# A change to a kernel

A Trainium2 kernel in Tile. Each change is traced through the code before it is run; then its result is given, and at the end why.

## The inputs

From the reference program:

~~~python
D_MODEL = 1024
BATCH = 1
SEQ = 256
DEPTH = 1
CTX_LEN = 256
GRID_W = 64
POOL_WINDOWS = (2, 4, 8, 16)
POOL_GROUPS = len(POOL_WINDOWS)
POOL_GROUP_DIM = 128
POOL_WIDTH = POOL_GROUPS * POOL_GROUP_DIM
GLA_HEADS = 4
GLA_DK = D_MODEL // 2
GLA_DV = D_MODEL
GLA_HK = GLA_DK // GLA_HEADS
GLA_HV = GLA_DV // GLA_HEADS
GLA_GATE_RANK = 16
GLA_GATE_NORMALIZER = 16.0
GLA_CHUNK = 64
N_BRANCHES = 2
IN_WIDTHS = (POOL_WIDTH, GLA_DK, GLA_DK, GLA_DV, GLA_DV, N_BRANCHES * D_MODEL, 2 * GLA_GATE_RANK)
IN_SPLITS = tuple(int(s) for s in np.cumsum(IN_WIDTHS)[:-1])
D_IN = int(sum(IN_WIDTHS))
N_GROUPS = 4
EXPERTS_PER_GROUP = 8
N_EXPERTS = N_GROUPS * EXPERTS_PER_GROUP
TOP_K_IN_GROUP = 2
D_EXPERT = D_MODEL // 2
MOD_CHUNKS = 6
EPS = 1e-6
DEPTH_2 = 2
CHUNK = 64
RMS_EPS = 1e-6
DN_WIDTH = D_MODEL // 2
DN_DHEAD = 128
DN_HEADS = DN_WIDTH // DN_DHEAD
DN_CONV = 4
SA_WIDTH = D_MODEL // 4
SA_DHEAD = 64
SA_HEADS = SA_WIDTH // SA_DHEAD
SA_DKV = SA_DHEAD
IDX_HEADS = 4
def setup_inputs(seed=0):
    out = dict(first_inputs(seed))
    for name, value in second_inputs(seed + 1).items():
        if name != "x":
            out[name + "_2"] = value
    return out
def setup_inputs(seed=0):
    import zlib
    import numpy as np
    out = dict(_drawn_inputs(seed))
    spreads = {}
    factors = {'router_grp_b': 8.0,
     'router_exp_b': 4.342,
     'hg_lb_2': 8.0,
     'hg_norm_2': 10.397,
     'gla_onorm_g': 2.914,
     'dn_norm_2': 5.892,
     'g_ffn_post_2': 3.044}
    for name, (base, spread) in spreads.items():
        noise = np.random.default_rng([zlib.crc32(name.encode()), seed]).standard_normal(out[name].shape)
        drawn = base * np.exp(spread * noise) if base else spread * noise
        out[name] = jnp.asarray(drawn.astype(out[name].dtype))
    for name, factor in factors.items():
        out[name] = (out[name] * factor).astype(out[name].dtype)
    return out
~~~

## The kernel

This version passes the check below. Parts that the changes do not touch are left out, as marked.

~~~python
import contextlib
import itertools
import numpy as _np
import concourse.bass as bass
import concourse.tile as tile
from concourse import mybir
F32 = mybir.dt.float32
F32R = mybir.dt.float32r
BF16 = mybir.dt.bfloat16
I32 = mybir.dt.int32
AF = mybir.ActivationFunctionType
OP = mybir.AluOpType
AX = mybir.AxisListType
P = 128
S = 256
D = 1024
KJ = D // P
# ... lines 18 to 22 left out
def _consts():
# ... lines 24 to 27 left out
    c["ident"] = (a == b)
    c["tri"] = same & (a <= b)
    c["ones"] = _np.ones((P, P))
# ... lines 31 to 33 left out
    for w, name in zip((2, 4, 8, 16), ("band0", "band1", "band2", "band3")):
        t = _np.arange(64)
        lo, hi = _np.clip(t - w // 2, 0, 64), _np.clip(t + w // 2, 0, 64)
        s = _np.arange(64)[:, None]
        m = ((s >= lo[None]) & (s < hi[None])) / (hi - lo)[None].astype(_np.float32) - _np.eye(64)
# ... lines 39 to 53 left out
class K:
# ... lines 55 to 60 left out
    def c(self, name):
        k = _CI[name]
        t, k = ((self.cst, k) if k < N_CONST1 else (self.cstb, k - N_CONST1) if k < N_CONST2
                else (self.cst2, k - N_CONST2))
        return t[:, k * P:(k + 1) * P]
    def wtile(self):
        return self.wst.tile([P, 2048], F32, name="w", tag="w")
    def slot(self, tag):
# ... lines 69 to 72 left out
        return self.wtile() if tag == "w" else self.t8("w8", tag) if tag in self.n8 else self.mw(tag)
    def load(self, dst, src):
        return self.nc.sync.dma_start(dst, src)
# ... lines 76 to 79 left out
    def bk(self, user="dense"):
        return self.bank(next(self.rings[user]))
# ... lines 82 to 92 left out
    def rsq(self, v, scale=1.0, tag=""):
        V, pool = self.nc.vector, self.sml
        n = v.shape[-1]
        k2 = -_np.sign(scale) * (abs(scale) / 2) ** (1 / 3)
# ... lines 97 to 99 left out
        V.tensor_scalar(t.bitcast(I32), v.bitcast(I32), 1, None, op0=OP.logical_shift_right)
# ... lines 101 to 117 left out
    def sums(self, x, tag):
# ... lines 119 to 122 left out
        self.nc.vector.tensor_scalar(v, ss[:, 0:1], ss[:, 1:2], D * EPS, op0=OP.add, op1=OP.add)
        return v
    normed0, first = None, []
    def diag(self, r, first=None):
        dg = self.sml.tile([P, P], F32, name="dg", tag="dg", bufs=2)
        ins = self.nc.vector.tensor_scalar(dg, self.c("ident"), r, None, op0=OP.mult).ins
# ... lines 129 to 132 left out
    def split(self, hi, lo, src):
        self.nc.scalar.copy(hi, src)
        with self.tc.issue_after(self.normed0) if self.normed0 else contextlib.nullcontext():
            self.nc.vector.tensor_sub(lo, src, hi.bitcast(F32))
    def hl(self, shape):
        hi = self.spl.tile([P, 1024], F32R, name="whi", tag="whi")
        lo = self.spl.tile([P, 1024], F32R, name="wlo", tag="wlo")
        n = shape[0] * shape[1]
        return [t[:, :n].rearrange("p (j c) -> p j c", j=shape[0]) for t in (hi, lo)]
    def mm(self, out, l, r, start=True, stop=True):
        return self.nc.tensor.matmul(out, l, r, start=start, stop=stop, skip_group_check=True)
# ... lines 144 to 147 left out
    def dense(self, view, pieces, X, evac, tokens=False, blocks=((0, P), (P, P)), apart=False, slot="w"):
# ... lines 149 to 152 left out
        for c0, n in pieces:
            self.load(w[:, :, o:o + n], view[:, :, c0:c0 + n])
            o += n
        if not isinstance(X, list):
            X = [X]
        accs = [self.bk() for _ in X]
        def mms(a, xh, xl, hi, lo, j0):
            for n in range(2):
                for j in range(4):
                    k = j0 + j
                    first, last = k == 0 and n == 0, k == kj - 1
                    if tokens:
                        ts = slice(n * P, (n + 1) * P)
                        self.mm3(a[:, n * S:n * S + width], xh[:, k, ts], xl[:, k, ts], hi[:, j, :], lo[:, j, :],
                                 first, last)
                    else:
                        s0, m = blocks[n]
                        self.mm3(a[:m, n * S:(n + 1) * S], hi[:, j, s0:s0 + m], lo[:, j, s0:s0 + m],
                                 xh[:, k, :], xl[:, k, :], first, last)
        parts = []
        for j0 in range(0, kj, 4):
            hi, lo = self.hl((4, width))
            self.split(hi, lo, w[:, j0:j0 + 4, :])
            if apart:
                parts.append((hi, lo, j0))
            else:
                for a, (xh, xl) in zip(accs, X):
                    mms(a, xh, xl, hi, lo, j0)
# ... lines 181 to 185 left out
    def build(self):
        tc, nc = self.tc, self.nc
        with (tc.tile_pool(name="const", bufs=1) as self.cp,
# ... lines 189 to 191 left out
              tc.tile_pool(name="ps", bufs=1, space=bass.MemoryType.PSUM) as self.psA):
            self.cst = self.cp.tile([P, N_CONST1 * P], F32, name="cst")
            self.x = self.cp.tile([P, 2, D], F32, name="x")
# ... lines 195 to 198 left out
            else:
                self.load(self.cst, self.i["consts"][:, :N_CONST1 * P])
                self.load(self.x, self.i["x"][0].rearrange("(t p) d -> p t d", t=2))
                self.ring(pre=(0, 1, 2, 3))
                with tc.tile_pool(name="v2t", bufs=1) as tp:
# ... lines 204 to 208 left out
            else:
# ... lines 210 to 213 left out
                self.load(self.out[0].rearrange("(t p) d -> p t d", t=2), self.x)
    n8 = dict(C=2, X=2, V=2, K=1, S=1)
    order1 = ("g3 h0 ga v3 start pb v2 h1 u1 v0 g0 v1 u0 m lr1 q1 k0 g2 g1 lr0 k1 h2 h3 la end q0").split()
    x_at, apart1 = 1, True
    emit1 = ("m m lr0 m lr1 q1 m v0 v1 k0 m q0 la g0 m m g1 h0 k1 v2 h1 m v3 m m m m u0 g3 m ga0 ga1 m g2 ga2 ga3 "
             "u1 h2 pb2 m h3 pb1 pb3 ga4 ga5 ga6 pb0 m ga7").split()
# ... lines 220 to 223 left out
    def block1(self):
        tc = self.tc
        with (tc.tile_pool(name="p8", bufs=1) as self.p8,
              tc.tile_pool(name="b1c", bufs=1) as self.b1p):
            self.ring(dense=(0, 1, 2), h0=(3, 4), h1=(5, 6), la=(3, 4, 5, 6), mod=(7,), out=(3, 4, 5, 6), pre=(0, 1, 2))
            with tc.tile_pool(name="g1", bufs=1) as self.gp:
# ... lines 230 to 234 left out
                    self.moe()
    def mod_tile(self, ci, j, ps, w, sm_):
        wv = self.i["w_mod"][0].rearrange("(p j) c -> p j c", j=KJ)
        self.load(w, wv[:, j, ci * 2048:(ci + 1) * 2048])
        for g in range(4):
            self.mm(ps[32 * g:32 * g + 32, :], sm_[:, j, :], w[:, g * 512:(g + 1) * 512], j == 0, j == KJ - 1)
    def mod_cols(self, msb):
        ps = self.bk("pre")
        out = ps[:, :32].rearrange("p (j n w) -> p j n w", n=2, w=2)
        cols = self.c("ident").rearrange("k (n h r) -> k h n r", n=2, h=2)
        for j in range(KJ):
# ... lines 246 to 265 stand in the diff
        T = lambda name, shape, dt=F32, tag=None, bufs=1: gp.tile([P, *shape], dt, name=name, tag=tag or name, bufs=bufs)
        h3 = lambda t: t.rearrange("p (j t) -> p j t", t=S)
        L = lambda k: self.level(k, self.order1)
        with L("start"):
            cT, n1g, mb = T("cT", (2, KJ)), T("n1g", (KJ,)), T("mb", (2, KJ))
            ld = nc.scalar.dma_start
            ld(cT[:, 0, :], i["c"][0].rearrange("(p j) -> p j", j=KJ))
            ld(cT[:, 1, :], i["c_ctx"].rearrange("(p j) -> p j", j=KJ))
# ... lines 274 to 280 stand in the diff
            V.memset(wl, 0.0)
            sm_, sg_ = T("sm_", (KJ, 32)), T("sg_", (2, KJ))
            V.memset(sm_, 0.0)
            wv = i["w_in"][0].rearrange("(p j) c -> p j c", j=KJ)
            self.table = nc.scalar.preload_act_table_set("natural_log_exp_and_others").ins
            with self.tc.issue_after(self.table):
                nc.scalar.activation(sg_, cT, AF.Exp, scale=-1.0)
            ld = nc.gpsimd.dma_start
            ld(n1g, i["norm1_g"][0].rearrange("(p j) -> p j", j=KJ))
            ld(mb, i["b_mod"][0, :2 * D].rearrange("(w p j) -> p w j", p=P, j=KJ))
            for d in range(2):
                ld(wl[:, :, 32 * d:32 * d + 16], wv[:, :, 5632 + 16 * d:5648 + 16 * d])
            ld(rows[0:4, :], i["gla_ab_f"][0].rearrange("(r c) -> r c", c=P))
            ld(rows[4:8, :], i["gla_ab_b"][0].rearrange("(r c) -> r c", c=P))
            ld(rows[8:12, :], i["pool_scale"][0].rearrange("(r c) -> r c", c=P))
            a2 = gp.tile([48, 512], F32, name="a2")
# ... lines 297 to 300 left out
            V.tensor_tensor(sm_[:, :, 0:2].rearrange("p j w -> p w j"), cT, sg_, op=OP.mult)
            psm = self.bk("mod")
            for j in range(KJ):
                self.mod_tile(0, j, psm, self.slot("XXCCKwwX"[j]), sm_)
                if j == self.x_at:
                    self.load(self.x, i["x"][0].rearrange("(t p) d -> p t d", t=2))
            self.m1 = T("m1", (512,))
            nc.gpsimd.memset(self.m1, 1.0)
            for z in (0, 256, 320, 384, 448):
                nc.gpsimd.memset(self.m1[:, z:z + 1], 0.0)
            nT = []
            for x in (ctx, self.x):
                o = h3(self.t8("nT", "V"))
                for t in range(2):
                    dg = self.diag(self.rsq(self.sums(x[:, t, :], ""), D ** 0.5))
                    for j0 in (0, 4):
                        ps = self.bk("pre")
                        for j in range(4):
                            self.mm(ps[:, j * P:(j + 1) * P],
# ... lines 320 to 326 stand in the diff
            onc = T("onc", (KJ,))
            for q in range(4):
                gq(onc[32 * q:32 * q + 32, :], i["gla_onorm_g"][0].rearrange("(p j) -> p j", j=KJ))
            self.cstb = bp.tile([P, (N_CONST2 - N_CONST1) * P], F32, name="cstb")
            gq(self.cstb, i["consts"][:, N_CONST1 * P:N_CONST2 * P])
            mc = self.mod_cols(msb)
            A, B = T("A", (2, KJ)), T("B", (2, KJ))
            with self.tc.issue_after(late):
                V.tensor_scalar(mb[:, 1, :], mb[:, 1, :], 1.0, None, op0=OP.add)
            wj = lambda n: mc[:, :, n, :].rearrange("p j w -> p w j")
            bc = lambda a: a[:, None, :].to_broadcast([P, 2, KJ])
            V.tensor_tensor(A, wj(1), bc(mb[:, 1, :]), op=OP.add)
            V.tensor_tensor(A, A, bc(n1g), op=OP.mult)
            V.tensor_tensor(B, wj(0), bc(mb[:, 0, :]), op=OP.add)
            CX = []
            for w, n, tag in ((1, nT[0], "C"), (0, nT[1], "X")):
                hi, lo = (h3(self.t8(m, tag, F32R)) for m in ("ah", "al"))
                for j in range(0, KJ, 2):
                    for q, eng in ((j, nc.scalar), (j + 1, V)):
                        a, b = A[:, w, q:q + 1], B[:, w, q:q + 1]
                        if eng is V:
                            V.tensor_scalar(n[:, q, :], n[:, q, :], a, b, op0=OP.mult, op1=OP.add)
                        else:
# ... lines 350 to 359 stand in the diff
        C, X = CX
        kall = self.t8("kall", "K").rearrange("p (h w t) -> p h w t", h=4, w=2)
        qT = T("qT", (4, S))
        vc, vx = (self.t8(n, "V").rearrange("p (t c) -> p t c", t=2) for n in ("vc", "vx"))
        sg = self.t8("sg", "S").rearrange("p (t c) -> p t c", t=2)
        lrT = gp.tile([48, 512], F32, name="lrT")
        G = dict(lrT=lrT, a2=a2, col=col, kall=kall, qT=qT, vc=vc, vx=vx, sg=sg, T=T, la={})
        wlh, wll = (l3(n, F32R) for n in ("wlh", "wll"))
        psl = self.bk()
        def lr(w):
            if w == 0:
                with self.tc.issue_after(late):
                    self.split(wlh, wll, wl)
            ah, al = CX[w]
            ts = slice(w * S, (w + 1) * S)
# ... lines 375 to 377 left out
        def k(n):
            def ev(*a):
                for w in range(2):
                    nc.scalar.copy(kall[:, 2 * n:2 * n + 2, w, :], a[w])
# ... lines 382 to 384 left out
        def v(n):
            def ev(*a):
                V.tensor_copy(vc[:, :, n * S:(n + 1) * S], a[0])
                nc.scalar.copy(vx[:, :, n * S:(n + 1) * S], a[1])
            self.dense(wv, [(1536 + 256 * n, 256)], [C, X], ev, tokens=True)
        def th(out, a, x):
            t = T("th", (2, S), bufs=2)
            with self.tc.issue_after(self.last_ln):
                nc.scalar.activation(t, a, AF.Tanh, scale=0.5)
# ... lines 394 to 408 left out
        def u(n):
            uN, pT = T("uN", (2, S)), T("pT", (2, S))
# ... lines 411 to 415 left out
            nc.scalar.copy(pT, h3(ps))
            ps = self.bk()
            for b in range(2):
                self.mm(ps[:, b * S:(b + 1) * S], pw[:, 2 * n + b, :], pT[:, b, :])
# ... lines 420 to 429 left out
        g1b = bp.tile([P, D], F32, name="g1b")
        self.g2b = bp.tile([P, D], F32, name="g2b")
        AB2 = bp.tile([P, 2, KJ], F32, name="AB2")
        self.A2, self.B2 = AB2[:, 0, :], AB2[:, 1, :]
        n2g = T("n2g", (KJ,))
        gq(n2g, i["norm2_g"][0].rearrange("(p j) -> p j", j=KJ))
        for d, c0 in ((g1b, 2 * D), (self.g2b, 5 * D)):
            gq(d, i["b_mod"][0:1, c0:c0 + D].to_broadcast([P, D]))
        for n, c0 in ((1, 3 * D), (0, 4 * D)):
            gq(AB2[:, n, :], i["b_mod"][0, c0:c0 + D].rearrange("(p j) -> p j", j=KJ))
        self.rw, self.rb = bp.tile([P, KJ, 36], F32, name="rw"), bp.tile([P, 36], F32, name="rb")
        gq(self.rw[:, :, :4], i["router_grp_w"][0].rearrange("(p j) c -> p j c", j=KJ))
        gq(self.rw[:, :, 4:], i["router_exp_w"][0].rearrange("(p j) c -> p j c", j=KJ))
        gq(self.rb[:, :4], i["router_grp_b"].to_broadcast([P, 4]))
# ... lines 444 to 466 stand in the diff
        for e in self.emit1:
            name, n = e.rstrip("0123456789"), e[len(e.rstrip("0123456789")):]
            with L(e if e in self.order1 else name):
                steps[name](*([int(n)] if n else []))
                if e == "k0":
                    for a in later:
                        self.load(*a)
        with L("end"):
            self.router()
        with L("end"):
            oh, ol = (h3(self.t8(n, "V", F32R)) for n in ("oh", "ol"))
            for j0 in range(0, KJ, 2):
                ps = self.bk("out")
                for j in range(2):
                    for t in range(2):
                        nc.tensor.transpose(ps[:, j * S + t * P:j * S + (t + 1) * P],
                                            sg[:, t, :].rearrange("p (f j) -> p j f", j=KJ)[:, j0 + j, :], self.c("ident"))
# ... lines 484 to 488 left out
        self.gates, self.g1b = gates, g1b
        return oh, ol
    def mixer1_out(self, oh, ol):
        nc, i = self.nc, self.i
        V = nc.vector
        h3 = lambda t: t.rearrange("p (j t) -> p j t", t=S)
        gates = self.gates
        with self.level("end", self.order1):
            mh, ml = (h3(self.t8(n, "X", F32R)) for n in ("mh", "ml"))
            gv_ = i["w_gla_br"][0].rearrange("(p j) c -> p j c", j=KJ)
            for n in range(4):
                s = slice(2 * n, 2 * n + 2)
# ... lines 501 to 511 left out
            def mm(t, k, hi, lo):
                ts = slice(t * P, (t + 1) * P)
                for n in range(2):
                    cs = slice(n * 512, (n + 1) * 512)
                    self.last_mm = self.mm3(ys[t][n], mh[:, k, ts], ml[:, k, ts], hi[:, 0, cs], lo[:, 0, cs], k == 0, k == KJ - 1).ins
            late = []
            for q in range(0, KJ, 2):
                w = self.slot(self.slots_o[q // 2]).rearrange("p (j c) -> p j c", j=2)
                self.last_load = self.load(w, wv[:, q:q + 2, :]).ins
                if q in self.fetch_o and "moe" in self.stages:
                    self.wfetch(1)
                for j in range(2):
                    k = q + j
                    hi, lo = (a[:, j:j + 1, :] for a in (self.xh, self.xl)) if q == 2 else self.hl((1, D))
                    self.split(hi, lo, w[:, j:j + 1, :])
                    mm(0, k, hi, lo)
                    if q in (0, 4):
                        mm(1, k, hi, lo)
                    else:
                        late.append((1, k, hi, lo))
            for t in range(2):
# ... lines 533 to 535 left out
                for n in range(2):
                    cs = slice(n * 512, (n + 1) * 512)
                    V.tensor_tensor(ys[t][n], ys[t][n], self.g1b[:, cs], op=OP.mult)
                    self.x_done = V.tensor_tensor(self.x[:, t, cs], self.x[:, t, cs], ys[t][n], op=OP.add).ins
    def gla_decay(self, h, d, G):
        nc, T = self.nc, G["T"]
        V = nc.vector
        ps = self.bk("la")
# ... lines 544 to 546 left out
        nc.scalar.activation(tmp, ps, AF.Abs, bias=b)
        V.tensor_scalar(la, ps, b, 0.0, op0=OP.add, op1=OP.min)
        with self.tc.issue_after(self.table):
            nc.scalar.activation(tmp, tmp, AF.Exp, scale=-1.0)
        self.last_ln = nc.scalar.activation(tmp, tmp, AF.Ln, bias=1.0).ins
        V.tensor_tensor(la, la, tmp, op=OP.subtract)
        G["la"][h, d] = la
    def gla_head(self, h, G):
        nc, T = self.nc, G["T"]
        V = nc.vector
        bk = lambda: self.bk(f"h{h % 2}")
        c3 = lambda t: t.rearrange("p (n t) -> p n t", t=64)
        kh, qh, vc, vx, sg = G["kall"][:, h], G["qT"][:, h, :], G["vc"], G["vx"], G["sg"]
        hs = slice(h * S, (h + 1) * S)
        qd, ki, st = [], [], [{}, {}]
        for d in range(2):
# ... lines 563 to 568 left out
            nc.scalar.activation(dec[:, :, None], last, AF.Exp, scale=1.0 / 16)
            lb = last.to_broadcast([P, 4, 64])
# ... lines 571 to 579 left out
            nc.scalar.activation(rem, rem, AF.Exp, scale=1.0 / 16)
            V.tensor_tensor(rem, rem, kh.rearrange("p w t -> p (w t)"), op=OP.mult)
            nc.scalar.activation(qe, cum, AF.Exp, scale=1.0 / 16)
            V.tensor_tensor(qe, qe, qh, op=OP.mult)
            nc.scalar.activation(ke, cum, AF.Exp, scale=-1.0 / 16)
# ... lines 585 to 588 left out
            for t in range(4):
                nc.tensor.transpose(ps[:, t * P:(t + 1) * P], rem[:, t * P:(t + 1) * P], self.c("ident"))
            kr = T("krN", (512,), bufs=3)
            nc.scalar.copy(kr, ps)
# ... lines 593 to 596 left out
            nc.scalar.copy(s, ps[:, :S])
            order = (0, 1, 2, 3) if d == 0 else (3, 2, 1, 0)
            for n in order:
# ... lines 600 to 603 left out
                r = slice(64 * (n % 2), 64 * (n % 2) + 64)
# ... lines 605 to 609 left out
        for d in range(2):
            ps = bk()
            for t in range(2):
                ts = slice(t * P, (t + 1) * P)
# ... lines 614 to 617 left out
            V.copy_predicated(w(s), self.c(("tri", "trit")[d]).bitcast(I32)[:, None, :].to_broadcast([P, 2, P]),
                              w(ps[:, :S]))
            sc.append(s)
        V.tensor_tensor(sc[0], sc[0], sc[1], op=OP.add)
        ps = bk()
        for t in range(2):
            o = ps[:, t * S:(t + 1) * S]
            self.mm(o, sc[0][:, t * P:(t + 1) * P], vx[:, t, hs], True, False)
            for n in (2 * t, 2 * t + 1):
                r = slice(64 * (n % 2), 64 * (n % 2) + 64)
# ... lines 628 to 642 left out
    def moe_setup(self):
        nc, i, mx = self.nc, self.i, self.mx
        V = nc.vector
# ... lines 646 to 665 left out
        self.xh, self.xl = (mx.tile([P, 2, D], F32R, name=n) for n in ("xnh", "xnl"))
    def router(self):
        V = self.nc.vector
        ps = self.bk("pre")
        for j in range(KJ):
            self.mm(ps[:, :36], self.B2[:, j:j + 1].to_broadcast([P, P]), self.rw[:, j, :], j == 0, j == KJ - 1)
        V.tensor_tensor(self.rb, ps[:, :36], self.rb, op=OP.add)
        V.tensor_tensor(self.rw, self.rw, self.A2[:, :, None].to_broadcast([P, KJ, 36]), op=OP.mult)
    def wfetch(self, n=1, after=None):
        for _ in range(n):
            if self.wnext < len(self.wparts):
# ... lines 677 to 679 left out
                if src is None:
                    self.rows = w.rearrange("p (k c) -> p k c", k=2)
                    for k, r in enumerate((self.i["final_norm_g"][None, :], self.i["g_mix_pre_2"][0:1, :])):
                        self.load(self.rows[:, k, :], r.to_broadcast([P, D]))
                    self.nc.vector.tensor_tensor(self.rows[:, 1, :], self.rows[:, 0, :], self.rows[:, 1, :], op=OP.mult)
                    continue
                w = w.rearrange("p (q j c) -> p q j c", q=len(src), j=src[0].shape[1])
                with self.tc.issue_after(after) if after else contextlib.nullcontext():
                    for q, v in enumerate(src):
                        self.load(w[:, q], v)
                self.wready.append([w[:, 0, j] for j in range(w.shape[2])] if len(src) == 1 else w)
    def load_first(self):
        for w, (e, j) in self.firsts:
            self.load(w, self.wfirst[e][0][:, 2 * j:2 * j + 2, :])
    def moe(self):
        tc, nc, mx = self.tc, self.nc, self.mx
        self.phase()
        self.ring(pre=(0, 1, 2, 7), acc=(3, 4, 5, 6))
# ... lines 698 to 711 left out
    def route(self, xh, xl, cw, pos, ovw, cnt):
        tc, nc, mx = self.tc, self.nc, self.mx
        V = nc.vector
# ... lines 715 to 721 left out
        self.accs = [[self.bk("acc") for n in range(2)] for t in range(2)]
        rs, pl = [], []
        for t in range(2):
            x = self.x[:, t, :]
            xT = xTs[:, :, t * P:(t + 1) * P]
            rs.append(self.rsq(self.sums(x, "r"), D ** 0.5, "r"))
            for j0 in (0, 4):
                ps = self.bk("pre")
                with tc.issue_after(self.last_mm):
                    for j in range(4):
                        nc.tensor.transpose(ps[:, j * P:(j + 1) * P], x.rearrange("p (f j) -> p j f", j=KJ)[:, j0 + j, :],
                                            self.c("ident"))
                nc.scalar.copy(xT[:, j0:j0 + 4, :], ps.rearrange("p (j t) -> p j t", j=4))
            ps = self.bk("pre")
# ... lines 736 to 738 left out
            with tc.issue_after(self.last_mm):
                for n in range(2):
                    self.mm(self.accs[t][n], self.c("ident"), x[:, n * 512:(n + 1) * 512], True, False)
        for t in range(2):
            r, ps = rs[t], pl[t]
            with tc.issue_after(self.x_done) if not t else contextlib.nullcontext():
# ... lines 745 to 755 left out
                V.tensor_tensor(em.rearrange("p (g e) -> p g e", g=4), lg[:, 8:].rearrange("p (g e) -> p g e", g=4),
                                mk[:, :, None].to_broadcast([P, 4, 8]), op=OP.add)
# ... lines 758 to 761 left out
                ps = self.bk("pre")
                if t:
                    self.mm(ps[:, :N_EXP], self.c("ones"), sel[:, 0, :], True, False)
# ... lines 765 to 768 left out
        for t in range(2):
# ... lines 770 to 772 left out
            for j0 in (0, 4):
                js = slice(j0, j0 + 4)
# ... lines 775 to 780 left out
        V.tensor_reduce(oc, over, axis=AX.XY, op=OP.add)
        ps = self.bk("pre")
        self.mm(ps[:1, :1], oc, self.c("ones")[:, :1])
# ... lines 784 to 795 left out
        V.tensor_tensor(ovw, over, cw, op=OP.mult)
# ... lines 797 to 799 left out
    def one_hot(self, g, t, pos):
        o = self.mx.tile([P, S], F32R, name="oh", tag="oh", bufs=2)
        self.last_oh = self.nc.vector.tensor_tensor(
            o.rearrange("p (e s) -> p e s", e=4), self.iota1[:, None, :].to_broadcast([P, 4, CAP]),
            pos[:, t, 4 * g:4 * g + 4, None].to_broadcast([P, 4, CAP]), op=OP.is_equal).ins
# ... lines 805 to 809 left out
    def overflow(self, xh, xl, ovw, hT, oh):
        tc, nc, i = self.tc, self.nc, self.i
        V = nc.vector
        f4 = [w.rearrange("p j c -> p (j c)") for w, _ in self.firsts]
        tl = lambda name, w: self.mx.tile([P, w], F32, name=name)
        for j in range(KJ):
            ps = self.bk("pre")
            for t in range(2):
                for x in (xh, xl):
                    self.mm(ps[:, t * P:(t + 1) * P], x[:, t, j * P:(j + 1) * P].bitcast(F32),
                            self.c("ident"), x is xh, x is xl)
            V.tensor_scalar(hT[:, j, :], ps[:, :S], self.A2[:, j:j + 1], self.B2[:, j:j + 1], op0=OP.mult, op1=OP.add)
        cnt, col, m = tl("e", 1), tl("ocol", 2), tl("om", N_EXP)
        V.memset(cnt, 0.0)
        with tc.For_i(0, N_EXP, 1) as e:
# ... lines 825 to 828 left out
            for f in range(4):
                ps = self.bk("pre")
                for k, n in enumerate(("moe_w1", "moe_w3")):
                    v = i[n][0].rearrange("e (p j) c -> e p j c", j=KJ)
                    w = f4[1 + k].rearrange("p (j c) -> p j c", j=KJ)
                    self.load(w, v[bass.ds(e, 1), :, :, f * P:(f + 1) * P].rearrange("e p j c -> (e p) j c"))
# ... lines 835 to 839 left out
            for n in range(2):
                cs = slice(n * 512, (n + 1) * 512)
                pss = [self.bk("pre") for _ in range(2)]
                for f in range(0, 4, 2):
                    w = f4[1 + f // 2].rearrange("p (f c) -> p f c", f=2)
                    self.load(w, v[bass.ds(e, 1), :, f:f + 2, cs].rearrange("e p f c -> (e p) f c"))
# ... lines 846 to 848 left out
                for t in range(2):
                    o = f4[3][:, t * 512:(t + 1) * 512]
                    V.scalar_tensor_tensor(o, pss[t], col[:, t:t + 1], self.g2b[:, cs], op0=OP.mult, op1=OP.mult)
                    self.mm(self.accs[t][n], self.c("ident"), o, False, False)
# ... lines 853 to 858 left out
        pair, before = None, None
# ... lines 860 to 887 left out
    def weighted(self, k, t, oh, cw):
        o = self.mx.tile([P, P], F32, name="ohw", tag="ohw", bufs=2)
        two = lambda a: a.rearrange("p (e s) -> p e s", e=2)
        self.nc.vector.tensor_tensor(two(o), two(oh[:, (k % 2) * P:(k % 2 + 1) * P].bitcast(F32)),
                                     cw[:, t, 2 * k:2 * k + 2, None].to_broadcast([P, 2, CAP]), op=OP.mult)
        return o
    def gather(self, xh, xl, oh, xg=None):
        nc, V = self.nc, self.nc.vector
        A, B = self.A2, self.B2
        if xg is None:
            xg = self.mx.tile([P, KJ, S], F32, name="xg", tag="xg")
        pss = [self.bk("pre") for _ in range(KJ // 2)]
        for t in range(2):
            for j in range(KJ):
# ... lines 902 to 904 left out
                if t and j % 2:
                    ps = pss[j // 2]
                    V.tensor_scalar(xg[:, j - 1, :], ps[:, :S], A[:, j - 1:j], B[:, j - 1:j], op0=OP.mult, op1=OP.add)
                    nc.scalar.activation(xg[:, j, :], ps[:, S:], AF.Identity, scale=A[:, j:j + 1], bias=B[:, j:j + 1])
        return xg
    def up(self, pr, xg, ohw):
        nc, V, mx = self.nc, self.nc.vector, self.mx
        h = []
        for _ in range(2):
            ps = self.bk("pre")
# ... lines 915 to 927 left out
        V.tensor_tensor(hid, hid, h[1], op=OP.mult)
# ... lines 929 to 931 left out
    def turn(self, sh, PT, pw, ohw):
        nc, V = self.nc, self.nc.vector
        ps = self.bk("pre")
        for j in range(4):
            nc.tensor.transpose(ps[:, j * P:(j + 1) * P], sh[:, :512].rearrange("s (p j) -> s j p", j=4)[:, j, :],
                                self.c("ident"))
        nc.scalar.copy(sh[:, 512:].rearrange("p (j s) -> p j s", j=4), ps.rearrange("p (j s) -> p j s", j=4))
        ps = self.bk("pre")
        for t in range(2):
            nc.tensor.transpose(ps[:, t * P:(t + 1) * P], ohw[t], self.c("ident"))
# ... lines 942 to 945 left out
    def down2(self, sh, PT, pw, ohw):
        hT = sh[:, 512:].rearrange("p (j s) -> p j s", j=4)
        ys = [self.bk("pre") for _ in range(2)]
# ... lines 949 to 955 left out
    def add(self, c, width, ps, sh, PT, pw, ohw, last=False):
        cs = slice(c * width, (c + 1) * width)
        n, o = divmod(c * width, 512)
        yg = sh[:, o if last else n * 512:][:, :width]
        self.nc.vector.scalar_tensor_tensor(yg, ps[:, :width], pw, self.g2b[:, cs], op0=OP.mult, op1=OP.mult)
        if c == 0:
            self.yhl = [self.spl.tile([P, 1024], F32R, name="wlo", tag="wlo") for _ in range(2)]
        yh, yl = (a[:, cs] for a in self.yhl)
        self.split(yh, yl, yg)
# ... lines 965 to 968 left out
    def down_last(self, *pair):
# ... lines 970 to 972 left out
        for c in range(5):
            if c < 4:
                pss.append(self.bk("pre"))
# ... lines 976 to 983 left out
    def gains(self, n):
        cs = slice(n * 512, (n + 1) * 512)
# ... lines 986 to 988 left out
        for t in range(2):
            self.nc.vector.tensor_tensor(self.x[:, t, cs], self.accs[t][n], self.rows[:, 1, cs], op=OP.mult)
        for t in range(2):
            self.square(self.accs[t][n], self.s1[t][:, n:n + 1])
    def finish(self):
        nc = self.nc
        self.tail = []
        for t in range(2):
            for j0 in (0, 4):
                ps = self.bank((0, 1, 2, 7)[2 * t + j0 // 4])
                for j in range(4):
                    nc.tensor.transpose(ps[:, j * P:(j + 1) * P],
                                        self.x[:, t, :].rearrange("p (f j) -> p j f", j=KJ)[:, j0 + j, :], self.c("ident"))
                self.tail.append((t, j0, ps))
        for t in range(2):
            for n in range(2):
                cs = slice(n * 512, (n + 1) * 512)
                nc.vector.tensor_tensor(self.x[:, t, cs], self.accs[t][n], self.rows[:, 0, cs], op=OP.mult)
                self.square(self.x[:, t, cs], self.s2[t][:, n:n + 1])
    def tail_factors(self, t):
        V = self.nc.vector
        a, b = self.s1[t], self.s2[t]
        V.tensor_scalar(a[:, 0:1], a[:, 0:1], a[:, 1:2], D * EPS, op0=OP.add, op1=OP.add)
        V.tensor_scalar(b[:, 0:1], b[:, 0:1], b[:, 1:2], None, op0=OP.add)
        V.scalar_tensor_tensor(b[:, 0:1], a[:, 0:1], EPS, b[:, 0:1], op0=OP.mult, op1=OP.add)
        return self.rsq(b[:, 0:1], D ** 0.5, "s")
    def scale_x(self):
        for t in range(2):
            r = self.rsq(self.s1[t][:, 0:1], D ** 0.5, "r")
            for n in range(2):
                cs = slice(n * 512, (n + 1) * 512)
                with self.tc.issue_after(self.normed0) if self.normed0 else contextlib.nullcontext():
                    self.nc.vector.tensor_scalar(self.x[:, t, cs], self.x[:, t, cs], r, None, op0=OP.mult)
    order = ("gates v1 z1 v0 chunks cq q1 hg q0 bq cf inv out z0 sp1 rest sp0 k0 ci qi k1 cg").split()
    emit = ("k0 k1 qi bq sp0 ci inv v1 v0 q1 q0 rest cq z0 z1 chunks cg sp1 hg").split()
    banks = dict(dense=(0, 1), delta=(2, 3, 4), hgrn=(5, 6), sparse=(7,), out=(0, 1, 6, 7), pre=(2, 3))
    plain, lates = 1, (5, 6)
    order2, emit2 = order, emit
    def vec2_load(self, tp):
        i, gq = self.i, self.nc.gpsimd.dma_start
        self.rows2 = []
        for l in range(2):
            rows = tp.tile([54, P], F32, name=f"rows2{l}")
            gq(rows[0:48, :], i["dn_conv_2"][l].rearrange("k (n c) -> (k n) c", c=P))
            gq(rows[48:49, :], i["dn_norm_2"][l:l + 1, :])
            for q in range(2):
                gq(rows[49:50, 64 * q:64 * q + 64], i["hg_norm_2"][l:l + 1, :])
            gq(rows[50:54, :], i["hg_lb_2"].rearrange("l (n c) -> (l n) c", c=P))
# ... lines 1037 to 1041 left out
            gq(al0[:, :4], i["dn_a_log_2"][l:l + 1, :].to_broadcast([P, 4]))
            gq(al0[:, 4:], i["dn_dt_bias_2"][l:l + 1, :].to_broadcast([P, 4]))
            self.rows2.append((rows, fr, al0))
    def vec2(self):
        nc, i, vp = self.nc, self.i, self.v2p
        self.v2 = []
        for l in range(2):
            v = {}
            rows, fr, al0 = self.rows2[l]
            ps = self.bk("pre")
            nc.tensor.transpose(ps[:, :54], rows, self.c("ident")[:54, :54])
            for q in range(2):
                nc.tensor.transpose(ps[:, 64 + 66 * q:130 + 66 * q], fr[q], self.c("ident")[:66, :66])
            col = vp.tile([P, 54], F32, name=f"col{l}")
            nc.scalar.copy(col, ps[:, :54])
            fc = vp.tile([P, 132], F32, name=f"fc{l}")
            nc.scalar.copy(fc, ps[:, 64:196])
# ... lines 1059 to 1063 left out
            nc.scalar.copy(al[:, 4:], al0[:, 4:])
            v["a"], v["dt"] = al[:, :4], al[:, 4:]
            lb = vp.tile([P, 2, 2], F32, name=f"lb{l}")
            if l == 0:
                e = vp.tile([P, 2, 2], F32, name="lbe")
                m = vp.tile([P, 2], F32, name="lbm")
                hl = col[:, 50:54].rearrange("p (l n) -> p l n", l=2)
                nc.vector.tensor_tensor(m, hl[:, 0, :], hl[:, 1, :], op=OP.max)
                nc.vector.tensor_tensor(e, hl, m[:, None, :].to_broadcast([P, 2, 2]), op=OP.subtract)
# ... lines 1073 to 1075 left out
                nc.vector.tensor_tensor(e, e, m[:, None, :].to_broadcast([P, 2, 2]), op=OP.mult)
# ... lines 1077 to 1082 left out
    def row(self, name, l):
        t = self.tmp("g")
        self.load(t, self.i[name][l:l + 1, :].to_broadcast([P, D]))
        return t
    def post_norm(self, t, ys, g):
        V = self.nc.vector
# ... lines 1089 to 1094 left out
        V.tensor_scalar(v, ss[:, 0:1], ss[:, 1:2], D * EPS, op0=OP.add, op1=OP.add)
        r = self.rsq(v, D ** 0.5, "a")
        for n in range(2):
            cs = slice(n * 512, (n + 1) * 512)
            V.scalar_tensor_tensor(self.x[:, t, cs], pg[:, cs], r, self.x[:, t, cs], op0=OP.mult, op1=OP.add)
    def pre_norm(self, t, g, hu):
        xg = self.tmp("xg")
        for n in range(2):
            cs = slice(n * 512, (n + 1) * 512)
            self.nc.vector.tensor_tensor(xg[:, cs], self.x[:, t, cs], g[:, cs], op=OP.mult)
        self.norm_T(t, xg, hu)
    def norm_T(self, t, xg, hu):
        nc = self.nc
        xj = xg.rearrange("p (f j) -> p j f", j=KJ)
        for j0 in (0, 4):
            ps = self.bk("pre")
            for j in range(4):
                nc.tensor.transpose(ps[:, j * P:(j + 1) * P], xj[:, j0 + j, :], self.c("ident"))
            self.put_T(t, j0, ps, hu)
    def put_T(self, t, j0, ps, hu):
        self.nc.scalar.copy(hu[:, j0:j0 + 4, t * P:(t + 1) * P], ps.rearrange("p (j t) -> p j t", j=4))
    def norm_scale(self, t, r, hh, hl, hu, rb):
        nc, V = self.nc, self.nc.vector
        ts = slice(t * P, (t + 1) * P)
        ps = self.bk("pre")
        self.mm(ps[:, :P], self.c("ones"), self.diag(r, t))
        nc.scalar.copy(rb[:, ts], ps[:, :P])
        os = self.spl.tile([P, 1024], F32R, name="whi", tag="whi").bitcast(F32).rearrange("p (j t) -> p j t", j=KJ)
        for j0 in (0, 4):
            o = os[:, j0:j0 + 4, :]
            V.tensor_tensor(o, hu[:, j0:j0 + 4, ts], rb[:, None, ts].to_broadcast([P, 4, P]), op=OP.mult)
            nc.scalar.copy(hh[:, j0:j0 + 4, ts], o)
            V.tensor_tensor(hl[:, j0:j0 + 4, ts], o, hh[:, j0:j0 + 4, ts].bitcast(F32), op=OP.subtract)
# ... lines 1128 to 1162 left out
                with tc.tile_pool(name="pre", bufs=1) as pp:
# ... lines 1164 to 1214 left out
    def down(self, view, order, dh, dl, post, l, pre, ln, late_):
# ... lines 1216 to 1219 left out
        def mm(t, k, hi, lo):
            ts = slice(t * P, (t + 1) * P)
            for n in range(2):
                cs = slice(n * 512, (n + 1) * 512)
                self.mm3(ys[t][n], dh[:, k, ts], dl[:, k, ts], hi[:, 0, cs], lo[:, 0, cs],
                         k == order[0], k == order[-1])
        tail = []
        for q in range(0, len(order), 2):
            w = self.wtile().rearrange("p (j c) -> p j c", j=2)
            self.load(w, view[:, order[q]:order[q] + 2, :])
            for j in range(2):
                k = order[q + j]
                late = q + j >= len(order) - late_
                if late and q + j < len(order) - 2:
                    hi, lo = (a.bitcast(F32R)[:, None, :] for a in self.late())
                else:
                    hi, lo = self.hl((1, D))
# ... lines 1237 to 1256 left out
    def conv(self, out, ps, taps, raw=None):
# ... lines 1258 to 1267 left out
    def mixer(self, l, mp, hh, hl, hu, rb):
        nc, v = self.nc, self.v2[l]
        V = nc.vector
# ... lines 1271 to 1275 left out
        T = lambda name, shape, dt=F32, tag=None, bufs=1: mp.tile([P, *shape], dt, name=name, tag=tag or name, bufs=bufs)
        X = (hh, hl)
        other = "AB"[self.side == "A"]
        wv = self.i["w_in_2"][l].rearrange("(p j) c -> p j c", j=KJ)
        ident = self.c("ident")
# ... lines 1281 to 1315 left out
        def load(n, u):
            def ev(a):
                for b in range(2):
                    c = 2 * u + b
                    self.conv(qkv[n][:, c, :], a[:, b, :],
                              [v["conv"][:, k, 4 * n + c:4 * n + c + 1] for k in range(4)],
                              T("raw", (S,), bufs=2) if b else None)
                x = qkv[n][:, 2 * u:2 * u + 2, :]
                self.silu2(T, x, x)
            self.dense(wv, [(512 * n + 256 * u, 256)], X, ev)
        oh, ol = (self.big(n, other) for n in ("oh", "ol"))
        sz, sg = T("sz", (2, 512)), T("sg", (2, S))
        qi, bq, cq, ci = (T(n, (2, S)) for n in ("qi", "bq", "cq", "ci"))
# ... lines 1329 to 1332 left out
        steps = dict(
# ... lines 1334 to 1343 left out
            ci=lambda: self.dense(wv, [(3276, 256)], X, lambda a: nc.scalar.copy(ci, a), tokens=True),
# ... lines 1345 to 1363 left out
        nc, V = self.nc, self.nc.vector
# ... lines 1365 to 1373 left out
        V.scalar_tensor_tensor(ga, ga, 0.0, gb, op0=OP.max, op1=OP.add)
        V.scalar_tensor_tensor(ga, ga, -1.0, v["a"][:, None, :].to_broadcast([P, 2, 4]), op0=OP.mult, op1=OP.mult)
        nc.scalar.activation(bt, baN[:, :, :4], AF.Exp, scale=-1.0)
        V.tensor_scalar(bt, bt, 1.0, None, op0=OP.add)
        V.reciprocal(bt, bt)
        ps = self.bk("delta")
# ... lines 1380 to 1407 left out
        ps = self.bk("delta")
        for t in range(2):
            for h in range(4):
                nc.tensor.matmul(ps[:, 4 * t + h:4 * t + h + 1], sq[:, h, t * P:(t + 1) * P], self.c("ones")[:, :1],
                                 start=True, stop=True, skip_group_check=True)
        return ps[:, :8]
    def delta_inverse(self, T, kT, gt):
        nc, V = self.nc, self.nc.vector
        ident = self.c("ident")
        hv = lambda a: a.rearrange("p (h c) -> p h c", h=4)
        E = gt["E"]
        ps = self.sumsq(T, kT)
# ... lines 1420 to 1470 left out
    def delta_rest(self, T, qkv, gt, dn):
        nc, V = self.nc, self.nc.vector
        ident = self.c("ident")
# ... lines 1474 to 1502 left out
        ps = self.sumsq(T, qT)
# ... lines 1504 to 1523 left out
        V = nc.vector
# ... lines 1525 to 1564 left out
        nc, V = self.nc, self.nc.vector
# ... lines 1566 to 1574 left out
        ps = self.bk("delta")
        for h in range(4):
            nc.tensor.transpose(ps[:, h * P:(h + 1) * P], o_[:, t, h, :], self.c("ident"))
# ... lines 1578 to 1582 left out
    def sparse(self, t, T, bq, kk2, vN, qi, ki2, wi, oh, ol):
        nc = self.nc
        V = nc.vector
# ... lines 1586 to 1611 left out
        mx, sm_ = T("mx", (4, 1), bufs=2), T("smx", (4, 1), bufs=2)
        V.tensor_reduce(mx, rl, axis=AX.X, op=OP.max, negate=True)
# ... lines 1614 to 1622 left out
                nc.tensor.transpose(ps[:, h * P:(h + 1) * P], rl[:, h, kt * P:(kt + 1) * P], self.c("ident"))
# ... lines 1624 to 1635 left out
        nc, V = self.nc, self.nc.vector
# ... lines 1637 to 1641 left out
        nc.scalar.activation(cf, cf, AF.Exp, scale=-1.0)
# ... lines 1643 to 1646 left out
        V.tensor_tensor_scan(fl(B), self.m1, fl(cf), 0.0, op0=OP.mult, op1=OP.add)
# ... lines 1648 to 1650 left out
        V = nc.vector
# ... lines 1652 to 1691 left out
        V.tensor_tensor(ck(ke), last.to_broadcast([P, 2, 4, 64]), ck(B), op=OP.subtract)
# ... lines 1693 to 1695 left out
        V.tensor_tensor(qs, qs, cq, op=OP.mult)
# ... lines 1697 to 1722 left out
        ps = self.bk("hgrn")
# ... lines 1724 to 1731 left out
        ps = self.bk("hgrn")
# ... lines 1733 to 1760 left out
~~~

## The check

Each version is built for the chip and then run in the instruction-level simulator with its race detector on. The run must end, and the outputs must be finite and agree with the reference within bounds. A version can fail by a data race, a semaphore race, a deadlock, NaN or inf, wrong values, a read of memory that it has not written, or a refusal by the build. The simulator fills memory that was never written with NaN and refuses most reads of bytes that still belong to an earlier tile. Tile gives a tile its slot at its first write; tiles of one tag take their slots in the order in which the code first writes them, while other ready work may be reordered; a deadlock over slots is found when the kernel is built. The race detector takes semaphore waits and drains, with what follows from them, as order. Queue order serves between TensorE's matmuls and transposes, except in the row-tile case below; on another engine it does not order a compute instruction's write after an earlier compute instruction's read, whatever the distance. It also counts as data races, when nothing orders them, two engines on one PSUM bank and 32-partition quadrant, reads included; two matmuls from different row tiles of one tiling mode into one bank and quadrant; and two Pool instructions in which different Q7 cores both read or both write the same 16 partitions, the cores being counted from each operand's start partition. A wait on an engine's compute instruction covers its earlier compute instructions. Most reads of SBUF or PSUM bytes last written under another tensor's name are refused, padding included.

## Change 1, to the kernel above

~~~diff
--- before.py
+++ after.py
@@ -246,20 +246,17 @@
             for h in range(2):
                 self.mm(out[64 * h:64 * h + 64, j], msb.rearrange("k (q j) -> k j q", j=KJ)[:, j, :], cols[:, h, :, 0:2])
         return out
-    def mod_row(self, msb, g0, dst, scale):
-        V = self.nc.vector
-        hi, lo = (a[:, 0, :] for a in self.hl((1, 512)))
-        self.split(hi, lo, msb)
+    def sum_row(self, acc, dst):
         for h in range(2):
-            r = 32 * (g0 + h)
-            ps = self.bk("pre")
-            l = self.idr[:, r:r + 1].to_broadcast([P, P])
-            self.mm(ps, l, hi, True, False)
-            self.mm(ps, l, lo, False, True)
-            d = dst[:, h * 512:(h + 1) * 512]
-            V.tensor_tensor(d, ps, d, op=OP.add)
-            if scale != 1.0:
-                V.tensor_scalar(d, d, scale, None, op0=OP.mult)
+            cs = slice(h * 512, (h + 1) * 512)
+            ps = self.bk("mod")
+            self.mm(ps, self.c("ones"), acc[:, cs])
+            self.nc.vector.tensor_tensor(dst[:, cs], ps, dst[:, cs], op=OP.add)
+    def sum_cols(self, acc, dst):
+        ps = self.bk("mod")
+        for j in range(KJ):
+            self.mm(ps[:, j:j + 1], acc.rearrange("p (q j) -> p j q", j=KJ)[:, j, :], self.c("ones")[:, :1])
+        self.nc.vector.tensor_tensor(dst, ps[:, :KJ], dst, op=OP.add)
     def mixer1(self):
         nc, i, gp, bp = self.nc, self.i, self.gp, self.b1p
         V = nc.vector
@@ -274,7 +271,7 @@
             ctx = self.t8("ctx", "S").rearrange("p (t d) -> p t d", t=2)
             self.load(ctx, i["ctx"][0].rearrange("(t p) d -> p t d", t=2))
             ld(self.cst, i["consts"][:, :N_CONST1 * P])
-            rows = gp.tile([16, P], F32, name="rows")
+            rows = T("rows", (2, S), tag="pT")[:16, 0, :P]
             V.memset(rows, 0.0)
             l3 = lambda n, dt=F32: T(n, (512,), dt, tag="la", bufs=8)[:, :384].rearrange("p (j c) -> p j c", j=KJ)
             wl = l3("wl")
@@ -320,7 +317,7 @@
                                     x[:, t, :].rearrange("p (f j) -> p j f", j=KJ)[:, j0 + j, :], dg)
                         nc.scalar.copy(o[:, j0:j0 + 4, t * P:(t + 1) * P], ps.rearrange("p (j t) -> p j t", j=4))
                 nT.append(o)
-            msb = T("msb", (512,))
+            msb = T("msb", (D,))[:, :512]
             late = nc.scalar.copy(msb, psm).ins
             later = []
             gq = lambda *a: later.append(a)
@@ -350,10 +347,8 @@
                             eng.activation(n[:, q, :], n[:, q, :], AF.Identity, scale=a, bias=b)
                     self.split(hi[:, j:j + 2, :], lo[:, j:j + 2, :], n[:, j:j + 2, :])
                 CX.append((hi, lo))
-            self.idr = T("idr", (P,), F32R)
             col = T("col", (16,))
             with self.tc.issue_after(late):
-                nc.scalar.copy(self.idr, self.c("ident"))
                 ps = self.bk("pre")
                 nc.tensor.transpose(ps[:, :16], rows, self.c("ident")[:16, :16])
                 V.tensor_copy(col, ps[:, :16])
@@ -444,23 +439,25 @@
         gq(self.rb[:, 4:], i["router_exp_b"].to_broadcast([P, N_EXP]))
         mods = itertools.count()
         md = {}
-        def cols(dst, mc, n):
-            V.tensor_tensor(dst, mc[:, :, n, 0], dst, op=OP.add)
         def m():
             n = next(mods)
-            ci, j = 1 + n // KJ, n % KJ
+            ci, j = 2 + n // 4, 2 * (n % 4)
             if j == 0:
-                md["ps"] = self.bk("mod")
-            self.mod_tile(ci, j, md["ps"], self.wtile(), sm_)
-            if j == KJ - 1:
-                s = T("msb", (512,))
-                nc.scalar.copy(s, md["ps"])
-                if ci == 1:
-                    self.mod_row(s, 0, g1b, 1.0)
-                    cols(self.B2, self.mod_cols(s), 1)
+                md["acc"] = T("macc", (D,), tag="msb")
+            acc, w = md["acc"], self.wtile().rearrange("p (j c) -> p j c", j=2)
+            self.load(w, i["w_mod"][0].rearrange("(p j) c -> p j c", j=KJ)[:, j:j + 2, ci * D:(ci + 1) * D])
+            for q in range(2):
+                f = sm_[:, j + q, 0:1]
+                if j + q == 0:
+                    V.tensor_scalar(acc, w[:, q, :], f, None, op0=OP.mult)
                 else:
-                    self.mod_row(s, 2, self.g2b, 1.0)
-                    cols(self.A2, self.mod_cols(s), 0)
+                    V.scalar_tensor_tensor(acc, w[:, q, :], f, acc, op0=OP.mult, op1=OP.add)
+            if j == KJ - 2:
+                if ci in (2, 5):
+                    self.sum_row(acc, g1b if ci == 2 else self.g2b)
+                else:
+                    self.sum_cols(acc, self.B2 if ci == 3 else self.A2)
+                if ci == 4:
                     V.scalar_tensor_tensor(self.A2, self.A2, 1.0, n2g, op0=OP.add, op1=OP.mult)
         steps = dict(k=k, q=q, v=v, g=g, ga=ga, u=u, pb=pb, lr=lr, m=m, h=lambda h: self.gla_head(h, G),
                      la=lambda: [self.gla_decay(h, d, G) for h in range(4) for d in range(2)])
~~~

### Trace

1. The diff, hunk by hunk.
 - `mod_row` goes; `sum_row` and `sum_cols` come. They use PSUM ring `mod` (bank 7), `self.c("ones")`, an SBUF `acc` and a `dst` that is read and rewritten.
 - `rows` moves from its own [16, 128] tile to a [128, 2, 256] tile of tag `pT`, sliced `[:16, 0, :P]`.
 - `msb` grows from 512 to 1024 columns and is sliced to the first 512.
 - `self.idr` and its ScalarE copy go.
 - `cols` goes; `m()` now walks chunks of 1024 columns, two j values per call, into `macc` (tag `msb`), with VectorE doing the multiply-adds.

2. `rows`. `V.memset(rows, 0.0)` covers 16 by 128, the DMAs write rows 0 to 11, and `nc.tensor.transpose(ps[:, :16], rows, ...)` reads 16 by 128. All bytes read were written under the name `rows`. Does sharing tag `pT` (one slot) with `u(n)` form a cycle? The transpose is traced before `steps` runs, so `rows` is finished before `pT` of u0 needs the slot, and nothing in the transpose needs `u`. This closes. The shape (2, S) equals that of `pT`, so the slot does not grow.

3. `msb`. `nc.scalar.copy(msb, psm)` writes columns 0 to 511; `mod_cols` reads `"k (q j) -> k j q"` over 64 × 8 = 512 columns. The unwritten upper half is never read. `mod_cols` is traced before the first `m`, so the slot passes to `macc` without a cycle. Space: `msb` gains 2048 bytes per partition, `rows` and `idr` give back 512 each, a net 1 KiB; the full total cannot be formed from the printed lines.

4. `idr`. Its printed reader was `mod_row`, which is removed with it. The block `with self.tc.issue_after(late):` keeps the transpose and the copy to `col`, so no wait in the printed lines depends on the removed copy.

5. The arithmetic of `m()`. `emit1` holds 16 entries `m`: two at the head, one after lr0, one after q1, one after k0, two after g0, one after h1, four after v3, one each after g3, ga1, pb2 and pb0. That gives 2+1+1+1+2+1+4+1+1+1+1 = 16. With `ci, j = 2 + n // 4, 2 * (n % 4)`:
 - n = 0: ci 2, j 0; new `macc`, q = 0 takes the `tensor_scalar` branch and writes all 1024 columns.
 - n = 3: ci 2, j 6; the finishing branch `j == KJ - 2`.
 - n = 7: ci 3, j 6; `sum_cols` into B2.
 - n = 11: ci 4, j 6; `sum_cols` into A2, then the `n2g` step.
 - n = 15: ci 5, j 6; `sum_row` into g2b.
 Four chunks (2 to 5) are covered once. The columns `ci * D:(ci + 1) * D` match the old 2048-wide chunks 1 and 2.

6. Values. Partition p, index j of the load is row 8p + j of `w_mod`; `sm_[:, j + q, 0:1]` is the factor for that row and w = 0, the column the old code took. Summing over j on VectorE and over p by a matmul with ones gives the complete product. In `sum_cols`, output partition q, column j is the sum for column 8q + j, which matches the `(p j)` layout of A2 and B2. The Trainium skill's page on the tensor engine says a matmul computes `lhsT.T @ rhs`, which is what both sums need. The formula is right.

7. Operands. `acc[:, cs]` is 512 fp32 columns, exactly one bank; the output is 128 partitions. `scalar_tensor_tensor` reads `w` and `acc` both from partition 0 and a [P, 1] scalar; the output lies exactly on the input `acc`. The `tensor_tensor` of the sums has one PSUM input. In `sum_cols`, eight single matmuls each with start set go to separate columns of one bank. Can the second's clear harm the first? The PSUM page of the Trainium skill says only bits are cleared, not data, and none of these columns is added to again. This closes.

8. Who wrote each operand before its first read? `acc`: by n = 0, above. `w`: by its load. `sm_`: by the memset and the product. `ones`: which constant tile holds it depends on lines left out. Now `dst`. For g1b the only printed write before use is in
 `for d, c0 in ((g1b, 2 * D), (self.g2b, 5 * D)):` `gq(d, i["b_mod"][0:1, c0:c0 + D].to_broadcast([P, D]))`.
 But `gq = lambda *a: later.append(a)`: that call only appends to a list. The DMA itself is created by
 `if e == "k0":` `for a in later:` `self.load(*a)`.
 So the load of g1b is traced after step k0. Is the first use of g1b after k0?

9. Walk `emit1` by hand: `m` (n=0), `m` (n=1), `lr0`, `m` (n=2), `lr1`, `q1`, `m` (n=3), `v0`, `v1`, `k0`, then the deferred loads. Call n = 3 has j = 6 = KJ - 2 and ci = 2, so it runs `self.sum_row(acc, g1b if ci == 2 else self.g2b)`, three entries before the loads. There the line is
 `self.nc.vector.tensor_tensor(dst[:, cs], ps, dst[:, cs], op=OP.add)`,
 which reads g1b[:, 0:512] and then g1b[:, 512:1024] as second input.

10. Could the scheduler put the load first? `L(...)` sets a level, which orders ready work, but the dependencies follow the order of tracing: the add is an earlier accessor of g1b, and the load is a later write of the same bytes, which must wait for it. So the load is held behind the add on every schedule. Does anything else fill g1b? `g1b = bp.tile([P, D], F32, name="g1b")` is a fresh tile without a memset in the printed lines. Was the order safe before? The old `m` finished chunk 1 only at j = 7, i.e. n = 7, the eighth `m`, after h1 and so after k0. The new chunking moved the first finish from n = 7 to n = 3, across the load.

11. The remaining destinations. B2 at n = 7, A2 at n = 11 and g2b at n = 15 all come after k0, so their bias loads precede them; `n2g` likewise. Only g1b is hit. Beyond that, the late load would replace the chunk-2 sum by the bare bias, so g1b would be wrong even with the read tolerated; that is met later.

12. Ranking. The add at n = 3 reads g1b before any instruction writes it, certain on every schedule. The add also writes g1b, so the tile can receive its slot there and the build has no printed reason to stop. The simulator meets unwritten bytes at that read, ahead of any comparison of outputs. The forecast is a read of memory never written.

Verdict before the run: it reads memory that it has not written, or goes out of bounds (chance of passing: 3 in 100).

### Result

The version read memory that it had not written, or went out of bounds.

~~~text
RuntimeError: Attempt to read data for sbuf tensor g1b_369 (id: 77) accessed memory that's uninitialized
~~~

## Trying a fix

Steps 8 to 10 found this fault: the message's `g1b_369` (id 77) is the `g1b` that `sum_row` adds to at n = 3. A repair must trace its bias load earlier; issuing that one load directly leaves the other deferred loads alone, whose destinations finish after k0.

~~~diff
--- before.py
+++ after.py
@@ -430,5 +430,5 @@
         gq(n2g, i["norm2_g"][0].rearrange("(p j) -> p j", j=KJ))
         for d, c0 in ((g1b, 2 * D), (self.g2b, 5 * D)):
-            gq(d, i["b_mod"][0:1, c0:c0 + D].to_broadcast([P, D]))
+            (self.load if d is g1b else gq)(d, i["b_mod"][0:1, c0:c0 + D].to_broadcast([P, D]))
         for n, c0 in ((1, 3 * D), (0, 4 * D)):
             gq(AB2[:, n, :], i["b_mod"][0, c0:c0 + D].rearrange("(p j) -> p j", j=KJ))
~~~

The load of `g1b` is now traced before every step, so the add at n = 3 must wait for it and no later load overwrites the sum. `g1b` has its own tag, so no space is added. The failing add came after its matmul, so `ones` was already written there. The risks are a shifted schedule, as the load stands outside any printed level, and a fault in the later chunks that the stop hid. Both look small. Chance of passing: 88 in 100.

The patched version passed the check.

The pass confirms the cause, and the patch cures it: the load of `g1b` now precedes the add at n = 3. No part of the change is given up; that load only leaves its place after `k0`. "A repair must trace its bias load earlier" is too strong: finishing the chunk-2 sum after `k0` in `m()` would also give the order. The patched version was not run on a chip.

## Why change 1 failed

The deciding rule is the code's trace order with the dependencies that Tile draws from it: outside a run-time loop, a read traced before the write of its bytes is not filled by that write. The earlier kernel ran the same kind of add, but only at `j == KJ - 1` of `1 + n // KJ`, at n = 7, after `k0`. A chip would be harmed too: the late load would overwrite the sum, leaving the bare bias in `g1b` (not run).

The trace in hindsight. The forecast was right, by the real cause. Steps 8 and 9 decided it: the deferred `gq`, then the walk of `emit1`. Step 10 answered rightly that the load could not come first. It rested on the printed lines for the claim that nothing else fills `g1b`, and the message confirms that claim. The second harm named in step 11, the late load replacing the sum, has the same cause and is absent from the patched version, where the load precedes the sum. Step 8 left the constant tile of `ones` to lines left out; the add that stopped the run depends on the matmul that reads `ones`, and the patched version passed, so `ones` was in place. Step 3 left the space total open; the build accepted it.

To carry over. When a change moves a read or a deferred load in trace order, for instance by regrouping a counted loop so that a chunk finishes at an earlier trip, find the first read of each destination, a read-modify-write included, and compare it with the place where the load of that destination is actually traced, not where it is listed.
